# A change to a kernel

A Trainium2 kernel in Tile for eight cores. Each change is traced through the code before it is run; then its result is given, and at the end why.

## The inputs

From the reference program:

~~~python
D_MODEL = 1024
BATCH = 1
SEQ = 512
DEPTH = 2
CHUNK = 64
Q_BLOCK = 128
N_MIXERS = 3
D_FF = 2816
EPS = 1e-6
A_HEADS = 8
A_KV_HEADS = 2
A_GROUP = A_HEADS // A_KV_HEADS
A_HEAD_DIM = 128
IDX_HEADS = 8
IDX_DIM = 64
TOPK_MAX = 256
A_SIZES = (A_HEADS * A_HEAD_DIM, A_KV_HEADS * A_HEAD_DIM, A_KV_HEADS * A_HEAD_DIM, IDX_HEADS * IDX_DIM, IDX_DIM, IDX_HEADS)
B_HEADS = 8
B_HEAD_DIM = 128
B_SIZES = (B_HEADS * B_HEAD_DIM, B_HEADS * B_HEAD_DIM, B_HEADS * B_HEAD_DIM, B_HEADS, B_HEADS * B_HEAD_DIM)
C_HEADS = 4
C_KEY_DIM = D_MODEL // 2
C_VAL_DIM = D_MODEL
C_HK = C_KEY_DIM // C_HEADS
C_HV = C_VAL_DIM // C_HEADS
C_GATE_RANK = 16
C_GATE_TAU = 16.0
C_SIZES = (C_KEY_DIM, C_KEY_DIM, C_VAL_DIM, C_VAL_DIM, C_GATE_RANK)
N_A = len(range(0, DEPTH, N_MIXERS))
N_B = len(range(1, DEPTH, N_MIXERS))
N_C = len(range(2, DEPTH, N_MIXERS))
kernel_name = "hybrid_dsa_fox_gla_macaron_adaln"
_drawn_inputs = setup_float32
def setup_float32(seed: int = 0) -> dict:
    key = jax.random.key(0)
    ks = jax.random.split(key, 24)
    nrm = lambda k, shape, s: jax.random.normal(k, shape, jnp.float32) * s
    D = D_MODEL
    return {
        "x": nrm(ks[0], (BATCH, SEQ, D), 1.0),
        "c": nrm(ks[1], (BATCH, D), 1.0),
        "mod_w": nrm(ks[2], (DEPTH, D, 9 * D), 0.5 * D ** -0.5),
        "mod_b": nrm(ks[3], (DEPTH, 9 * D), 0.02),
        "ffn1_w_gu": nrm(ks[4], (DEPTH, D, 2 * D_FF), D ** -0.5),
        "ffn1_w_down": nrm(ks[5], (DEPTH, D_FF, D), D_FF ** -0.5),
        "ffn2_w_gu": nrm(ks[6], (DEPTH, D, 2 * D_FF), D ** -0.5),
        "ffn2_w_down": nrm(ks[7], (DEPTH, D_FF, D), D_FF ** -0.5),
        "post_gain": 1.0 + nrm(ks[8], (DEPTH, D), 0.02),
        "dsa_w_in": nrm(ks[9], (N_A, D, sum(A_SIZES)), D ** -0.5),
        "dsa_q_gain": 1.0 + nrm(ks[10], (N_A, A_HEAD_DIM), 0.02),
        "dsa_k_gain": 1.0 + nrm(ks[11], (N_A, A_HEAD_DIM), 0.02),
        "dsa_w_out": nrm(ks[12], (N_A, A_HEADS * A_HEAD_DIM, D), (A_HEADS * A_HEAD_DIM) ** -0.5),
        "fox_w_in": nrm(ks[13], (N_B, D, sum(B_SIZES)), D ** -0.5),
        "fox_f_bias": jax.random.uniform(ks[14], (N_B, B_HEADS), jnp.float32, 1.0, 4.0),
        "fox_q_gain": 1.0 + nrm(ks[15], (N_B, B_HEAD_DIM), 0.02),
        "fox_k_gain": 1.0 + nrm(ks[16], (N_B, B_HEAD_DIM), 0.02),
        "fox_w_out": nrm(ks[17], (N_B, B_HEADS * B_HEAD_DIM, D), (B_HEADS * B_HEAD_DIM) ** -0.5),
        "gla_w_in": nrm(ks[18], (N_C, D, sum(C_SIZES)), D ** -0.5),
        "gla_w_gate_up": nrm(ks[19], (N_C, C_GATE_RANK, C_KEY_DIM), C_GATE_RANK ** -0.5),
        "gla_b_gate": nrm(ks[20], (N_C, C_KEY_DIM), 0.1),
        "gla_o_gain": 1.0 + nrm(ks[21], (N_C, C_HV), 0.02),
        "gla_w_out": nrm(ks[22], (N_C, C_VAL_DIM, D), C_VAL_DIM ** -0.5),
    }
def setup_float32(seed=0):
    import zlib
    import numpy as np
    out = dict(_drawn_inputs(seed))
    spreads = {}
    factors = {'dsa_q_gain': 8.0, 'dsa_k_gain': 8.0, 'fox_q_gain': 21.596, 'fox_k_gain': 8.0}
    for name, (base, spread) in spreads.items():
        noise = np.random.default_rng([zlib.crc32(name.encode()), seed]).standard_normal(out[name].shape)
        drawn = base * np.exp(spread * noise) if base else spread * noise
        out[name] = __import__('jax').numpy.asarray(drawn.astype(out[name].dtype))
    for name, factor in factors.items():
        out[name] = (out[name] * factor).astype(out[name].dtype)
    return out
def setup_inputs():
    return {k: jnp.asarray(v).astype(jnp.bfloat16) for k, v in setup_float32(0).items()}
~~~

## The kernel

This version passes the check below.

~~~python
import numpy as np
import ml_dtypes
import concourse.bass as bass
from concourse import mybir
AX = ("core_a", "core_b", "hbm")
RG = [list(range(8))]
F32 = mybir.dt.float32
F16 = mybir.dt.float16
BF = mybir.dt.bfloat16
ACT = mybir.ActivationFunctionType
ALU = mybir.AluOpType
AXX = mybir.AxisListType.X
EPS = 1e-6
NEG = -1e30
L_A2A = 2.8
L_AG = 2.5
L_KK = 2.0
HOP = 0.13
FILL = 0.6
def input_shard_spec():
    return {
        "ffn1_w_down": (None, AX, None),
        "ffn2_w_down": (None, AX, None),
    }
class Clocked:
    log = []
    def __init__(self, engine, kind):
        self.engine, self.kind = engine, kind
    def __getattr__(self, name):
        f = getattr(self.engine, name)
        def call(out, *args, **kw):
            n = 1
            for ap in (out,) + (args[:1] if self.kind != "pe" and hasattr(args[0], "shape") else ()):
                m = 1
                for d in ap.shape[1:]:
                    m *= d
                n = max(n, m)
            if self.kind == "pe":
                fp32 = name == "matmul" and args[0].dtype == F32
                t = max(n, 12) * 0.00056 * (4 if fp32 else 1)
            elif self.kind == "act":
                t = 0.095 + n * 0.00083
            else:
                fast = name in ("tensor_copy", "tensor_scalar") and n > 64
                t = 0.065 + n * (0.0008 if fast else 0.00104)
            Clocked.log.append((self.kind, t))
            return f(out, *args, **kw)
        return call
class At:
    def __init__(self, t):
        self.t = t
POLL = object()
BULK = object()
def kernel(tc, ins, outs):
    nc = tc.nc
    out = outs[0]
    pid = nc.sync.partition_id()
    c_id = nc.inline_tensor(np.eye(128, dtype=np.float32).astype(ml_dtypes.bfloat16), name="c_id")
    tri = (np.arange(384)[None, :] >= np.arange(128)[:, None]).astype(ml_dtypes.bfloat16)
    c_tri = nc.inline_tensor(tri, name="c_tri")
    cm = np.where(np.arange(128)[None, :] <= np.arange(128)[:, None], 0.0, NEG).astype(ml_dtypes.bfloat16)
    c_cm = nc.inline_tensor(cm, name="c_cm")
    am = np.zeros((8, 32, 2, 512), np.float32)
    for c in range(8):
        for h in range(2):
            for t in range(32):
                tok = 256 * h + 32 * c + t
                am[c, t, h] = np.where(np.arange(512) < (tok // 64 + 1) * 64, 0.0, NEG)
    c_am = nc.inline_tensor(am.reshape(256, 1024).astype(ml_dtypes.bfloat16), name="c_am")
    ee = np.zeros((32, 4, 128), np.float32)
    for j in range(4):
        for i in range(32):
            ee[i, j, 32 * j + i] = 1.0
    c_ee = nc.inline_tensor(ee.reshape(32, 512).astype(ml_dtypes.bfloat16), name="c_ee")
    ii = np.zeros((128, 32), np.float32)
    ii[np.arange(128), np.arange(128) % 32] = 1.0
    c_ii = nc.inline_tensor(ii, name="c_ii")
    with tc.sbuf_pool(name="wt", bufs=1) as wt, \
            tc.sbuf_pool(name="st", bufs=1) as st, tc.sbuf_pool(name="wk", bufs=2) as wk, \
            tc.psum_pool(name="ps", bufs=2) as ps:
        nc.scalar.preload_act_table_set("natural_log_exp_and_others")
        epsc = st.tile([128, 1], F32, name="epsc")
        nc.vector.memset(epsc[:], EPS)
        rows = st.tile([32, 128], BF, name="rows")
        nc.vector.memset(rows[:], 0.0)
        nc.scalar.dma_start(out=rows[0:8, :], in_=ins["c"][0].rearrange("(k p) -> k p", p=128))
        ident_b = st.tile([128, 128], BF, name="ident_b")
        nc.scalar.dma_start(out=ident_b[:], in_=c_id[:, :])
        nc.scalar.dma_start(out=rows[8:24, :], in_=ins["post_gain"][:, :].rearrange("l (k p) -> (l k) p", p=128))
        for i, nm in enumerate(["dsa_q_gain", "dsa_k_gain", "fox_q_gain", "fox_k_gain"]):
            nc.scalar.dma_start(out=rows[24 + i:25 + i, :], in_=ins[nm][0:1, :])
        xr = wt.tile([64, 1024], BF, name="xr", tag="wo1")
        chain = []
        def load(dst, src, free=False, **kw):
            d = nc.sync.dma_start(out=dst, in_=src, **kw)
            if not free:
                if len(chain) >= 2:
                    tc.add_manual_dep(d.ins, chain[-2].ins.name,
                                      mybir.DependencyInfo(mybir.DependencyClass.Sync, mybir.DependencyReason.DATA),
                                      reason="bounded loads in flight")
                chain.append(d)
        mod_groups = [(0, 0, 3), (0, 24, 6), (1, 0, 9)]
        mod_t, mod_b = [], []
        def mod_load(gi):
            layer, t0, T = mod_groups[gi]
            t = wt.tile([128, 8, T * 128], BF, name=f"modw{gi}", tag=("sh8", "sh12", "sh18")[gi])
            src = ins["mod_w"][layer].rearrange("(k p) f -> p k f", p=128)
            n = (1, 4, 8)[gi]
            for i in range(n):
                ks = slice(8 // n * i, 8 // n * (i + 1))
                load(t[:, ks], src[:, ks, bass.ds(pid * (T * 128) + t0 * 128, T * 128)], free=gi == 0)
            b = st.tile([1, T * 128], BF, name=f"modb{gi}")
            load(b[:], ins["mod_b"][layer:layer + 1, bass.ds(pid * (T * 128) + t0 * 128, T * 128)], free=gi == 0)
            mod_t.append(t)
            mod_b.append(b)
        ffn_w = {}
        def ffn_load(layer, which):
            g = wt.tile([128, 8, 352], BF, name=f"wg{layer}{which}", tag="wg", bufs=2)
            u = wt.tile([128, 8, 352], BF, name=f"wu{layer}{which}", tag="wu", bufs=2)
            d = wt.tile([128, 3, 1024], BF, name=f"wd{layer}{which}", tag="wd", bufs=2)
            src = ins[f"ffn{which}_w_gu"][layer].rearrange("(k p) f -> p k f", p=128)
            for t, o in ((g, 0), (u, 2816)):
                for k in (0, 4):
                    load(t[:, k:k + 4], src[:, k:k + 4, bass.ds(pid * 352 + o, 352)])
            sd = ins[f"ffn{which}_w_down"][layer]
            load(d[:, 0:2, :], sd[0:256, :].rearrange("(k p) d -> p k d", p=128))
            load(d[:96, 2, :], sd[256:352, :])
            ffn_w[(layer, which)] = (g, u, d)
        for h in range(2):
            nc.sync.dma_start(out=xr[32 * h:32 * h + 32, :], in_=ins["x"][0][bass.ds(pid * 32 + 256 * h, 32), :])
        mod_load(0)
        ffn_load(0, 1)
        din = ins["dsa_w_in"][0].rearrange("(k p) f -> p k f", p=128)
        widx = wt.tile([128, 8, 584], BF, name="widx")
        wiw = st.tile([128, 8, 8], BF, name="wiw")
        for i in range(2):
            load(widx[:, 4 * i:4 * i + 4], din[:, 4 * i:4 * i + 4, 1536:2120])
        wdup = wt.tile([128, 8, 9, 2, 64], BF, name="wdup", tag="sh18")
        mod_load(1)
        am_b = st.tile([32, 2, 512], BF, name="am_b")
        load(am_b[:], c_am[bass.ds(pid * 32, 32), :].rearrange("p (h n) -> p h n", h=2))
        ii_f = st.tile([128, 32], F32, name="ii_f")
        load(ii_f[:], c_ii[:, :])
        wqkv = wt.tile([128, 3, 8, 128], BF, name="wqkv", tag="sh8")
        kv = nc.sync.snap((pid >> 2) * 128)
        load(wqkv[:, 0], din[:, :, bass.ds(pid * 128, 128)])
        load(wqkv[:, 1], din[:, :, bass.ds(kv + 1024, 128)])
        load(wqkv[:, 2], din[:, :, bass.ds(kv + 1280, 128)])
        ee_b = st.tile([32, 512], BF, name="ee_b")
        load(ee_b[:], c_ee[:, :])
        wo0 = wt.tile([128, 1, 1024], BF, name="wo0")
        load(wo0[:, 0], ins["dsa_w_out"][0][bass.ds(pid * 128, 128), :])
        ffn_load(0, 2)
        ffn_load(1, 1)
        ident = st.tile([128, 128], F16, name="ident")
        nc.vector.tensor_copy(ident[:], ident_b[:])
        ones_d = st.tile([128, 128], BF, name="ones_d")
        nc.vector.memset(ones_d[:], 1.0 / 1024)
        ones_h = st.tile([128, 128], BF, name="ones_h")
        nc.vector.memset(ones_h[:], 1.0 / 128)
        ones_64 = st.tile([128, 128], F16, name="ones_64")
        nc.vector.memset(ones_64[:], 1.0 / 64)
        one2 = st.tile([1, 2], F16, name="one2")
        nc.vector.memset(one2[:], 0.0)
        nc.vector.memset(one2[:, 0:1], 1.0)
        one1 = st.tile([1, 1], F32, name="one1")
        nc.vector.memset(one1[:], 1.0)
        PB = {"a": 2, "b": 2}
        cur = [0]
        def pt(shape, dt=F32, tag="a"):
            t = tag if tag == "b" else tag + str(cur[0])
            return ps.tile(shape, dt, name="ps_" + t, tag=t, bufs=PB[tag])
        oacc = ps.tile([128, 2, 256], F32, name="oacc", bufs=1)
        idle = ps.tile([128, 512], F32, name="idle", bufs=1)
        zeros = st.tile([128, 512], BF, name="zeros")
        nc.vector.memset(zeros[:], 0.0)
        PE, DV, AC = Clocked(nc.tensor, "pe"), Clocked(nc.vector, "dve"), Clocked(nc.scalar, "act")
        def own(shape, dt, name, bufs=1):
            return wk.tile(shape, dt, name=name + str(cur[0]), bufs=bufs)
        tri_b = cm_b = wf = wff = fb = wo1 = None
        def late_loads_fn():
            nonlocal tri_b, cm_b, wf, wff, fb, wo1
            mod_load(2)
            tri_b = st.tile([128, 384], BF, name="tri_b")
            load(tri_b[:], c_tri[:, :])
            cm_b = st.tile([128, 128], BF, name="cm_b")
            load(cm_b[:], c_cm[:, :])
            fin = ins["fox_w_in"][0].rearrange("(k p) f -> p k f", p=128)
            wf = wt.tile([128, 4, 8, 128], BF, name="wf", tag="sh8")
            for i, o in enumerate((2048, 1024, 0, 3080)):
                load(wf[:, i], fin[:, :, bass.ds(pid * 128 + o, 128)])
            wff = st.tile([128, 8], BF, name="wff")
            load(wff[:].unsqueeze(2), fin[:, :, bass.ds(pid + 3072, 1)], allow_slow_non_contiguous=True)
            fb = st.tile([128, 1], BF, name="fb")
            load(fb[:], ins["fox_f_bias"][0:1, bass.ds(pid, 1)].to_broadcast([128, 1]))
            wo1 = wt.tile([128, 1, 1024], BF, name="wo1", tag="wo1")
            load(wo1[:, 0], ins["fox_w_out"][0][bass.ds(pid * 128, 128), :])
            ffn_load(1, 2)
        cps = pt([128, 8], BF, "b")
        PE.transpose(cps[:], rows[0:8], ident_b[0:8, 0:8])
        ccol = st.tile([128, 8], F32, name="ccol")
        DV.tensor_copy(ccol[:], cps[:])
        condf = st.tile([128, 8], F32, name="condf")
        DV.tensor_scalar(condf[:], ccol[:], -40.0, None, ALU.max)
        AC.activation(condf[:], condf[:], ACT.Exp, scale=-1.0)
        DV.tensor_scalar(condf[:], condf[:], 1.0, None, ALU.add)
        DV.reciprocal(condf[:], condf[:])
        DV.tensor_tensor(condf[:], ccol[:], condf[:], ALU.mult)
        cond = st.tile([128, 8, 2], F16, name="cond")
        DV.tensor_copy(cond[:, :, 0], condf[:])
        DV.tensor_tensor(cond[:, :, 1], condf[:], cond[:, :, 0], ALU.subtract)
        xs = [st.tile([128, 8, 32], F32, name=f"xs{h}") for h in range(2)]
        xps = pt([128, 8, 64], BF, "b")
        for dt in range(8):
            PE.transpose(xps[:, dt, :], xr[:, 128 * dt:128 * dt + 128], ident_b[0:64, 0:64])
        for h in range(2):
            DV.tensor_copy(xs[h][:], xps[:, :, 32 * h:32 * h + 32])
        def allgather(dst, src, stream=None):
            with tc.collective(replica_groups=RG, shared_outs=[dst], sems=1, stream=stream) as cc:
                n = cc.remote_dma_broadcast_einops(dst, src, remote_sem=cc.sems[0], repeat="R p f -> S p R f")
                cc.wait_inc(cc.sems[0], n, acquire=[dst])
        def alltoall(dst, src, stream=None):
            with tc.collective(replica_groups=RG, shared_outs=[dst], sems=1, stream=stream) as cc:
                n = cc.remote_dma_broadcast_einops(dst, src, remote_sem=cc.sems[0], rearrange="R p S f -> S p R f")
                cc.wait_inc(cc.sems[0], n, acquire=[dst])
        mods = [[st.tile([128, 8], F32, name=f"mods{l}{j}") for j in range(9)] for l in range(2)]
        def mod_compute(gi):
            layer, t0, T = mod_groups[gi]
            p = pt([128, T, 2], F32, "b")
            for t in range(T):
                for k in range(8):
                    PE.matmul(p[:, t, :], mod_t[gi][:, k, 128 * t:128 * t + 128], cond[:, k, :],
                                     start=(k == 0), stop=False)
                PE.matmul(p[:, t, :], mod_b[gi][:, 128 * t:128 * t + 128], one2[:], start=False, stop=True)
            yield 0.0
            psb = wk.tile([128, T, 2], F32, name="modsb")
            DV.tensor_copy(psb[:], p[:])
            o = wk.tile([128, T], F32, name=f"modo{gi}", bufs=1)
            DV.tensor_tensor(o[:], psb[:, :, 0], psb[:, :, 1], ALU.add)
            g = st.tile([128, 8, T], F32, name=f"modg{gi}")
            allgather(g[:], o[:], "m")
            return g
        def mod_finish(gi, g):
            layer, t0, T = mod_groups[gi]
            gf = g[:].rearrange("p r t -> p (r t)")
            for j in range(t0 // 8, (t0 + 8 * T) // 8):
                s = gf[:, 8 * j - t0:8 * j - t0 + 8]
                m = mods[layer][j]
                if j in (1, 4, 7):
                    DV.tensor_scalar(m[:], s, 1.0, None, ALU.add)
                elif j in (2, 8):
                    DV.tensor_scalar(m[:], s, 0.5, None, ALU.mult)
                else:
                    DV.tensor_copy(m[:], s)
        def mcol(layer, j, dt):
            return mods[layer][j][:, dt:dt + 1]
        def mvec(layer, j):
            return mods[layer][j][:].unsqueeze(2).to_broadcast([128, 8, 32])
        def rstd(src):
            sq = own([128, 8, 32], BF, name="sq")
            AC.activation(sq[:], src, ACT.Square)
            yield 0.0
            ms = pt([128, 32], F32, "b")
            for dt in range(8):
                PE.matmul(ms[:], ones_d[:], sq[:, dt, :], start=(dt == 0), stop=(dt == 7))
            yield 0.0
            r = own([128, 32], F32, name="rstd")
            rq = wk.tile([128, 32], F32, name="rq")
            AC.activation(rq[:], ms[:], ACT.Ln, bias=epsc[:])
            AC.activation(r[:], rq[:], ACT.Exp, scale=-0.5)
            yield 0.0
            return r
        def bc_r(r):
            return r[:].unsqueeze(1).to_broadcast([128, 8, 32])
        def norm_mod(layer, j, h, split=False):
            t = own([128, 8, 32], F32, name="nt")
            DV.tensor_tensor(t[:], xs[h][:], mvec(layer, j + 1), ALU.mult)
            yield None
            r = yield from rstd(xs[h][:])
            t2 = wk.tile([128, 8, 32], F32, name="nt2")
            DV.tensor_tensor(t2[:], t[:], bc_r(r), ALU.mult)
            hown = own([128, 8, 32], F16, name="hown")
            lo = None
            if not split:
                DV.tensor_tensor(hown[:], t2[:], mvec(layer, j), ALU.add)
            else:
                hf = wk.tile([128, 8, 32], F32, name="hf", bufs=1)
                lo = own([128, 8, 32], F16, name="hlo")
                DV.tensor_tensor(hf[:], t2[:], mvec(layer, j), ALU.add)
                DV.tensor_copy(hown[:], hf[:])
                DV.tensor_tensor(lo[:], hf[:], hown[:], ALU.subtract)
            G = own([128, 8, 256], F16, name="G", bufs=2)
            allgather(G[:], hown[:].rearrange("p a b -> p (a b)"), h)
            return G, hown, lo
        def gview(G, dt):
            return G[:].rearrange("p r (a b) -> p r a b", a=8)[:, :, dt, :]
        def rb(ap):
            return ap.rearrange("p (r b) -> p r b", r=8)
        def logistic(dst, src):
            AC.activation(dst, src, ACT.Exp, scale=-1.0)
            AC.activation(dst, dst, ACT.Ln, bias=1.0)
            AC.activation(dst, dst, ACT.Exp, scale=-1.0)
        def down_rs(layer, j_gate, h, d, rhs):
            send = own([128, 8, 8, 32], F16, name="send")
            def evac(pair, p):
                for q in range(2):
                    dt = 2 * pair + q
                    dst = send[:, :, dt, :]
                    src = p[:, q].rearrange("p (s b) -> p s b", s=8)
                    if q == 0:
                        AC.activation(dst, src, ACT.Copy, scale=mcol(layer, j_gate, dt))
                    else:
                        DV.tensor_scalar(dst, src, mcol(layer, j_gate, dt), None, ALU.mult)
            last = None
            for pair in range(4):
                yield BULK
                p = pt([128, 2, 256], F32, "a")
                for q in range(2):
                    dt = 2 * pair + q
                    for ft, (a, m) in enumerate(rhs):
                        PE.matmul(p[:, q], d[:m, ft, 128 * dt:128 * dt + 128], a,
                                  start=(ft == 0), stop=(ft == len(rhs) - 1))
                end = yield None
                if last:
                    yield At(last[2])
                    evac(*last[:2])
                    yield None
                last = (pair, p, end)
            yield At(last[2])
            evac(*last[:2])
            recv = own([128, 8, 256], F16, name="recv")
            alltoall(recv[:], send[:].rearrange("p s a b -> p s (a b)"), h)
            yield L_A2A
            acc = pt([128, 256], F32, "b")
            for r in range(8):
                PE.matmul(acc[:], ident[:], recv[:, r, :], start=(r == 0), stop=(r == 7))
            yield 0.0
            xv = xs[h][:].rearrange("p a b -> p (a b)")
            DV.tensor_tensor(xv, xv, acc[:], ALU.add)
            yield 0.0
        def ffn(layer, which, h, G, j_gate):
            g, u, d = ffn_w[(layer, which)]
            rhs = []
            def gate(p, aT, m):
                gx = own([128, 256], F32, name="gx")
                DV.tensor_scalar(gx[:m], p[:m, 0, :], -40.0, None, ALU.max)
                w2 = own([128, 256], F32, name="gu")
                DV.tensor_tensor(w2[:m], gx[:m], p[:m, 1, :], ALU.mult)
                s = own([128, 256], F32, name="silu")
                logistic(s[:m], gx[:m])
                yield 0.0
                DV.tensor_tensor(aT[:m, :], w2[:m], s[:m], ALU.mult)
            last = None
            for ft in range(3):
                m = 128 if ft < 2 else 96
                yield BULK
                aT = own([128, 256], F16, name=f"aT{ft}_")
                p = pt([128, 2, 256], F32, "a")
                for w_i, w in enumerate((g, u)):
                    for k in range(8):
                        PE.matmul(rb(p[:m, w_i, :]), w[:, k, 128 * ft:128 * ft + m], gview(G, k),
                                  start=(k == 0), stop=(k == 7))
                end = yield None
                if last:
                    yield At(last[3])
                    yield from gate(*last[:3])
                    yield None
                last = (p, aT, m, end)
                rhs.append((aT[:m, :], m))
            yield At(last[3])
            yield from gate(*last[:3])
            yield 0.0
            yield from down_rs(layer, j_gate, h, d, rhs)
        def proj(w, G):
            p = pt([128, 256], F32, "a")
            for k in range(8):
                PE.matmul(rb(p[:]), w[:, k, :], gview(G, k), start=(k == 0), stop=(k == 7))
            return p
        def headnorm_a(p):
            sq = own([128, 256], BF, name="hsq", bufs=2)
            AC.activation(sq[:], p[:], ACT.Square)
            return sq
        def headnorm_b(p, sq, gain, o):
            ms = pt([128, 256], F32, "b")
            PE.matmul(ms[:], ones_h[:], sq[:], start=True, stop=True)
            yield 0.0
            r = own([128, 256], F32, name="hr")
            AC.activation(r[:], ms[:], ACT.Ln, bias=epsc[:])
            AC.activation(r[:], r[:], ACT.Exp, scale=-0.5)
            yield 0.0
            DV.scalar_tensor_tensor(o, p[:], gain, r[:], ALU.mult, ALU.mult)
        def qkv(wq, wk_, wv, G, h, gq, gk, qn, knv):
            yield BULK
            pq = proj(wq, G)
            end = yield None
            yield BULK
            pk = proj(wk_, G)
            endk = yield None
            yield At(end)
            sq = headnorm_a(pq)
            yield 0.0
            yield from headnorm_b(pq, sq, gq, qn)
            yield BULK
            pv = proj(wv, G)
            endv = yield None
            yield At(endk)
            sk = headnorm_a(pk)
            yield 0.0
            yield from headnorm_b(pk, sk, gk, knv)
            yield At(endv)
            vf = own([128, 256], F16, name="vf")
            DV.tensor_copy(vf[:], pv[:])
            yield 0.0
            vp = pt([128, 2, 128], F16, "b")
            for b in range(2):
                PE.transpose(vp[:, b, :], vf[:, 128 * b:128 * b + 128], ident[:])
            yield 0.0
            vT = st.tile([128, 2, 128], F16, name=f"vT{h}")
            DV.tensor_copy(vT[:], vp[:])
            yield 0.0
            return vT
        def softmax(i, S):
            n = 128 * (i + 1)
            nm = own([128, 1], F32, name="nm")
            DV.tensor_reduce(nm[:], S[:, 0:n], AXX, ALU.max, negate=True)
            yield 0.0
            P = own([128, 512], F16, name="P", bufs=2)
            sm = own([128, 1], F32, name="sm", bufs=2)
            AC.activation(P[:, 0:n], S[:, 0:n], ACT.Exp, bias=nm[:], accum_out=sm[:])
            return P, sm
        def pv_apply(i, P, sm, vTs, oT):
            rs = own([128, 1], F32, name="rs")
            DV.reciprocal(rs[:], sm[:])
            dg = own([128, 128], F16, name="dg")
            DV.tensor_scalar(dg[:], ident[:], rs[:], None, ALU.mult)
            yield 0.0
            pp = pt([128, 4, 128], F32, "a")
            for kt in range(i + 1):
                PE.matmul(pp[:, kt, :], P[:, 128 * kt:128 * kt + 128], dg[:], start=True, stop=True)
            yield 0.0
            PT = own([128, 4, 128], F16, name="PT")
            DV.tensor_copy(PT[:, 0:i + 1, :], pp[:, 0:i + 1, :])
            yield 0.0
            for kt in range(i + 1):
                PE.matmul(oT[:, 128 * (i % 2):128 * (i % 2) + 128], vTs[kt // 2][:, kt % 2, :], PT[:, kt, :], start=(kt == 0), stop=(kt == i))
            yield 0.0
        def attend(h, logits, vTs):
            oT = oacc[:, h]
            sms = []
            for b in range(2):
                S = pt([128, 512], F32, "a")
                i = 2 * h + b
                logits(S, b, 128 * (i + 1))
                sms.append((i, S, (yield None)))
            for b in range(2):
                i, S, end = sms[b]
                yield At(end)
                sms[b] = yield from softmax(i, S)
                yield 0.0
            for b in range(2):
                yield from pv_apply(2 * h + b, *sms[b], vTs, oT)
            return oT
        def dup_index_weights():
            for k in range(0, 8, 2):
                for cp in range(2):
                    DV.tensor_copy(wdup[:, k:k + 2, :, cp, :], widx[:, k:k + 2, 0:576].rearrange("p k (h d) -> p k h d", d=64))
                yield 0.3
            DV.tensor_copy(wiw[:], widx[:, :, 576:584])
        kn0 = st.tile([128, 512], F16, name="kn0")
        D = {"KK": {}, "vT": {}}
        def dsa(h):
            nk = 256 * (h + 1)
            G, hi, lo = yield from norm_mod(0, 3, h, split=True)
            hl = own([128, 8, 2, 32], F16, name="hl")
            AC.copy(hl[:, :, 0, :], hi[:])
            DV.tensor_copy(hl[:, :, 1, :], lo[:])
            yield 0.0
            kp = pt([128, 2, 32], F32, "b")
            for k in range(8):
                PE.matmul(kp[:].rearrange("p a b -> p (a b)"), wdup[:, k, 8].rearrange("p a b -> p (a b)"), hl[:, k].rearrange("p a b -> p (a b)"), start=(k == 0), stop=(k == 7))
            yield 0.0
            kf = own([128, 32], F32, name="kf")
            DV.tensor_copy(kf[:], kp[:, 1, :])
            DV.tensor_tensor(kf[:], kf[:], kp[:, 0, :], ALU.add)
            kk = own([128, 2, 32], F16, name="kk")
            DV.tensor_copy(kk[:, 0, :], kf[:])
            DV.tensor_tensor(kk[:, 1, :], kf[:], kk[:, 0, :], ALU.subtract)
            KK = st.tile([128, 8, 64], F16, name=f"KK{h}")
            allgather(KK[:], kk[:].rearrange("p a b -> p (a b)"), ("k", h))
            def landed():
                yield 0.8 + L_KK
                D["KK"][h] = KK
            spawn(landed())
            yield None
            qp = pt([128, 8, 2, 32], F32, "a")
            for hd in range(8):
                if hd % 4 == 0:
                    yield BULK
                for k in range(8):
                    PE.matmul(qp[:, hd].rearrange("p a b -> p (a b)"), wdup[:, k, hd].rearrange("p a b -> p (a b)"), hl[:, k].rearrange("p a b -> p (a b)"), start=(k == 0), stop=(k == 7))
                if hd % 4 == 3:
                    yield None
            wps = pt([128, 2], F32, "b")
            for q in range(4):
                n = 0
                for k in range(8):
                    for s in (hi, lo):
                        PE.matmul(wps[32 * q:32 * q + 32, :], s[:, k, :],
                                         wiw[:, k].rearrange("p (g t) -> p g t", t=4)[:, :, q],
                                         start=(n == 0), stop=(n == 15))
                        n += 1
            yield 0.0
            qf = own([128, 8, 32], F32, name="qf")
            AC.copy(qf[:], qp[:, :, 1, :])
            yield 0.0
            DV.tensor_tensor(qf[:], qf[:], qp[:, :, 0, :], ALU.add)
            iq = own([128, 8, 32], F16, name="iq")
            DV.tensor_copy(iq[:], qf[:])
            DV.tensor_tensor(iq[64:128], qf[64:128], iq[64:128], ALU.subtract)
            iw = own([128, 2], F32, name="iw")
            DV.tensor_scalar(iw[:], wps[:], 8 ** -0.5 * 64 ** -0.5, None, ALU.mult)
            yield 0.0
            while h not in D["KK"] or 0 not in D["KK"]:
                yield POLL
            sp = pt([32, 512], F32, "a")
            for g in range(2):
                dp = pt([128, 512], F32, "a")
                for kh in range(h + 1):
                    kview = D["KK"][kh][:].rearrange("p r (z b) -> p r z b", z=2)
                    for z in range(2):
                        PE.matmul(rb(dp[:, 256 * kh:256 * kh + 256]), iq[:, 4 * g:4 * g + 4, :].rearrange("p a b -> p (a b)"),
                                         kview[:, :, z, :], start=(z == 0), stop=(z == 1))
                yield 0.0
                rl = own([128, 512], F32, name="rl")
                DV.tensor_scalar(rl[:, 0:nk], dp[:, 0:nk], 0.0, iw[:, g:g + 1], ALU.max, ALU.mult)
                yield 0.0
                PE.matmul(sp[:, 0:nk], ii_f[:], rl[:, 0:nk], start=(g == 0), stop=(g == 1))
            yield 0.0
            work = [own([32, nk], F32, name=f"tk{i}_") for i in range(2)]
            DV.tensor_tensor(work[0][:, 0:nk], sp[:, 0:nk], am_b[:, h, 0:nk], ALU.add)
            yield 0.0
            qn = st.tile([128, 256], F16, name=f"qn{h}")
            def select():
                cur = 0
                for it in range(16):
                    m8 = wk.tile([32, 8], F32, name="m8")
                    DV.max(m8[:], work[cur][:, 0:nk])
                    yield 0.0
                    DV.match_replace(work[1 - cur][:, 0:nk], m8[:], work[cur][:, 0:nk], -3e38)
                    yield 0.0
                    cur = 1 - cur
                bias = own([32, 512], BF, name="tkbias")
                t = own([32, 512], F32, name="rl")
                DV.tensor_scalar(t[:, 0:nk], work[cur][:, 0:nk], -2e38, NEG, ALU.is_gt, ALU.mult)
                DV.tensor_tensor(bias[:, 0:nk], t[:, 0:nk], am_b[:, h, 0:nk], ALU.min)
                MB = wk.tile([32, 8, nk], BF, name=f"MB{h}", bufs=1)
                allgather(MB[:], bias[:, 0:nk], h)
                yield L_KK + 0.4 * h
                return MB
            def project():
                D["vT"][h] = yield from qkv(wqkv[:, 0], wqkv[:, 1], wqkv[:, 2], G, h, qgs[:, 0:1], cols[:, 25:26], qn[:],
                                            kn0[:, 256 * h:256 * h + 256])
            spawn(project())
            MB = yield from select()
            while h not in D["vT"] or 0 not in D["vT"]:
                yield POLL
            def logits(S, b, n):
                PE.matmul(S[:, 0:n], qn[:, 128 * b:128 * b + 128], kn0[:, 0:n], start=True, stop=False)
                for j in range(4):
                    PE.matmul(S[:, 0:n], ee_b[:, 128 * j:128 * j + 128], MB[:, 4 * b + j, 0:n], start=False, stop=(j == 3))
            oT = yield from attend(h, logits, D["vT"])
            o = own([128, 256], F16, name="o")
            DV.tensor_copy(o[:], oT)
            yield 0.0
            yield from down_rs(0, 5, h, wo0, [(o[:], 128)])
        kn1 = st.tile([128, 512], F16, name="kn1")
        ncum = st.tile([128, 512], F16, name="ncum")
        X = {"vT": {}, "nh": {}, "cum": {}}
        def fox(h):
            G, _, _ = yield from norm_mod(1, 3, h)
            yield L_AG
            yield BULK
            zp = pt([1, 256], F32, "b")
            for k in range(8):
                PE.matmul(rb(zp[:]), wff[:, k:k + 1], gview(G, k), start=(k == 0), stop=(k == 7))
            yield 0.0
            zr = own([1, 256], F32, name="zr")
            AC.copy(zr[:], zp[:])
            yield None
            qn = st.tile([128, 256], F16, name=f"qn{h}")
            def forget():
                zt = pt([128, 2], F32, "b")
                for b in range(2):
                    PE.matmul(zt[:, b:b + 1], zr[:, 128 * b:128 * b + 128], one1[:], start=True, stop=True)
                yield 0.0
                z = own([128, 2], F32, name="fz")
                DV.tensor_tensor(z[:], zt[:], fb[:].to_broadcast([128, 2]), ALU.add)
                a = own([128, 2], F32, name="fa")
                DV.scalar_tensor_tensor(a[:], z[:], -1.0, z[:], ALU.mult, ALU.max)
                yield 0.0
                AC.activation(a[:], a[:], ACT.Exp, scale=-1.0)
                AC.activation(a[:], a[:], ACT.Ln, bias=1.0)
                DV.tensor_scalar(z[:], z[:], 0.0, None, ALU.min)
                yield 0.0
                nlf = own([128, 2], F32, name="nlf")
                DV.tensor_tensor(nlf[:], a[:], z[:], ALU.subtract)
                nh = st.tile([128, 2, 2], F16, name=f"nh{h}")
                DV.tensor_copy(nh[:, 0, :], nlf[:])
                DV.tensor_tensor(nh[:, 1, :], nlf[:], nh[:, 0, :], ALU.subtract)
                X["nh"][h] = nh
                yield 0.0
                while 0 not in X["nh"]:
                    yield POLL
                cp = pt([128, 256], F32, "b")
                terms = [(X["nh"][0], tt, slice(0, 256), slice(128, 384)) for tt in range(2)] if h else []
                terms += [(nh, 0, slice(0, 256), slice(0, 256)), (nh, 1, slice(128, 256), slice(0, 128))]
                for ti, (src, tt, oc, tcs) in enumerate(terms):
                    for s in range(2):
                        PE.matmul(cp[:, oc], src[:, s, tt:tt + 1].to_broadcast([128, 128]), tri_b[:, tcs],
                                         start=(ti == 0 and s == 0), stop=(ti == len(terms) - 1 and s == 1))
                yield 0.0
                nv = ncum[:, 256 * h:256 * h + 256]
                DV.tensor_copy(nv, cp[:])
                DV.tensor_tensor(nv[64:128], cp[64:128], nv[64:128], ALU.subtract)
                yield 0.0
                X["cum"][h] = 1
            spawn(forget())
            X["vT"][h] = yield from qkv(wf[:, 2], wf[:, 1], wf[:, 0], G, h, qgs[:, 1:2], cols[:, 27:28], qn[:],
                                        kn1[:, 256 * h:256 * h + 256])
            yield BULK
            pg = proj(wf[:, 3], G)
            yield 0.0
            sg = own([128, 256], F32, name="sg")
            DV.tensor_scalar(sg[:], pg[:], -40.0, None, ALU.max)
            yield 0.0
            logistic(sg[:], sg[:])
            yield None
            while 0 not in X["vT"] or h not in X["cum"]:
                yield POLL
            def logits(S, b, n):
                PE.matmul(S[:, 0:n], qn[:, 128 * b:128 * b + 128], kn1[:, 0:n], start=True, stop=False)
                PE.matmul(S[:, 0:n], ones_64[:], ncum[:, 0:n], start=False, stop=False)
                PE.matmul(S[:, n - 128:n], ident_b[:], cm_b[:], start=False, stop=True)
            oT = yield from attend(h, logits, X["vT"])
            o = own([128, 256], F16, name="o")
            DV.tensor_tensor(o[:], oT, sg[:], ALU.mult)
            yield 0.0
            yield from down_rs(1, 5, h, wo1, [(o[:], 128)])
        def post(layer, h):
            pg = cols[:, 8 + 8 * layer:16 + 8 * layer].unsqueeze(2).to_broadcast([128, 8, 32])
            t = own([128, 8, 32], F32, name="nt")
            DV.tensor_tensor(t[:], xs[h][:], pg, ALU.mult)
            r = yield from rstd(xs[h][:])
            dst = xs[h] if layer == 0 else own([128, 8, 32], BF, name="xb")
            DV.tensor_tensor(dst[:], t[:], bc_r(r), ALU.mult)
            yield 0.0
            return dst
        def final(h):
            xb = yield from post(1, h)
            op = pt([32, 8, 128], BF, "b")
            for dt in range(8):
                PE.transpose(op[:, dt, :], xb[:, dt], ident_b[:])
            yield 0.0
            ob = wk.tile([32, 1024], BF, name="ob", bufs=1)
            DV.tensor_copy(ob[:], op[:].rearrange("p a b -> p (a b)"))
            full = wt.tile([32, 8, 1024], BF, name="full", tag="sh18")
            allgather(full[:], ob[:], h)
            nc.sync.dma_start(out=out[0, 256 * h:256 * h + 256, :].rearrange("(r i) d -> i r d", r=8), in_=full[:])
            yield 0.0
        live = []
        free = {"pe": 0.0, "dve": 0.0, "act": 0.0}
        class Stream:
            def __init__(self, gen, h, ready):
                self.gen, self.h, self.ready, self.send, self.rank, self.bulk = gen, h, ready, None, len(order), False
                order.append(self)
        order = []
        active = [None]
        def spawn(gen):
            live.append(Stream(gen, cur[0], active[0].end))
        def advance(s):
            gap = s.ready - free["pe"]
            if gap > 0.5:
                for _ in range(min(int(gap * FILL / 0.22), 40)):
                    nc.tensor.matmul(idle[:], zeros[:, 0:128], zeros[:], start=True, stop=True)
                free["pe"] = s.ready
            cur[0] = s.h
            active[0] = s
            s.end = s.ready
            Clocked.log.clear()
            try:
                y = s.gen.send(s.send)
            except StopIteration:
                live.remove(s)
                y = None
            t, kind = s.ready, None
            for e, d in Clocked.log:
                if kind not in (None, e):
                    t += HOP
                t = max(t, free[e]) + d
                free[e] = t
                kind = e
            s.send = s.end = t
            s.bulk = y is BULK
            if y is POLL:
                s.ready = t + 0.2
            elif isinstance(y, At):
                s.ready = max(s.ready, y.t)
            elif y is not None and y is not BULK:
                s.ready = t + (HOP if kind else 0.0) + y
        def drive(gen):
            while True:
                try:
                    next(gen)
                except StopIteration as e:
                    return e.value
        def run():
            while live:
                advance(min(live, key=lambda s: (max(s.ready, free["pe"] if s.bulk else 0.0), s.rank)))
        M = {}
        def mod_stream():
            yield 4.0
            yield from dup_index_weights()
            yield At(12.5)
            g = yield from mod_compute(1)
            yield L_KK
            mod_finish(1, g)
            M[1] = 1
            while ("mixed", 1) not in M:
                yield POLL
            late_loads_fn()
            yield 12.0
            g = yield from mod_compute(2)
            yield L_KK
            mod_finish(2, g)
            M[2] = 1
        def stream(h):
            yield from ffn(0, 1, h, first[h], 2)
            while 1 not in M:
                yield POLL
            yield from dsa(h)
            M["mixed", h] = 1
            G, _, _ = yield from norm_mod(0, 6, h)
            yield L_AG
            yield from ffn(0, 2, h, G, 8)
            yield from post(0, h)
            while 2 not in M:
                yield POLL
            G, _, _ = yield from norm_mod(1, 0, h)
            yield L_AG
            yield from ffn(1, 1, h, G, 2)
            yield from fox(h)
            G, _, _ = yield from norm_mod(1, 6, h)
            yield L_AG
            yield from ffn(1, 2, h, G, 8)
            yield from final(h)
        ET = mybir.EngineType
        with tc.manual_schedule(engines={ET.PE, ET.DVE, ET.Activation}):
            first = []
            for h in range(2):
                cur[0] = h
                r = drive(rstd(xs[h][:]))
                hown = own([128, 8, 32], F16, name="hown")
                DV.tensor_tensor(hown[:], xs[h][:], bc_r(r), ALU.mult)
                G = own([128, 8, 256], F16, name="G", bufs=2)
                allgather(G[:], hown[:].rearrange("p a b -> p (a b)"), h)
                first.append(G)
            mg = drive(mod_compute(0))
            mod_finish(0, mg)
            for h in range(2):
                for dt in range(8):
                    v = gview(first[h], dt)
                    if dt % 2:
                        AC.activation(v, v, ACT.Identity, scale=mcol(0, 1, dt), bias=mcol(0, 0, dt))
                    else:
                        DV.tensor_scalar(v, v, mcol(0, 1, dt), mcol(0, 0, dt), ALU.mult, ALU.add)
            cps2 = pt([128, 32], BF, "b")
            PE.transpose(cps2[:], rows[:], ident_b[0:32, 0:32])
            cols = st.tile([128, 32], F32, name="cols")
            DV.tensor_copy(cols[:], cps2[:])
            qgs = st.tile([128, 2], F32, name="qgs")
            DV.tensor_scalar(qgs[:, 0:1], cols[:, 24:25], 128 ** -0.5, None, ALU.mult)
            DV.tensor_scalar(qgs[:, 1:2], cols[:, 26:27], 128 ** -0.5, None, ALU.mult)
            free.update(pe=0.0, dve=0.0, act=0.0)
            for h, gen in enumerate((stream(0), stream(1), mod_stream())):
                live.append(Stream(gen, min(h, 1), 0.0))
            run()
~~~

## The check

Each version is built for the chip and then run in the instruction-level simulator with its race detector on. The run must end, and the outputs must be finite and agree with the reference within bounds. A version can fail by a data race, a semaphore race, a deadlock, NaN or inf, wrong values, a read of memory that it has not written, or a refusal by the build. The simulator fills memory that was never written with NaN and refuses most reads of bytes that still belong to an earlier tile. Tile gives a tile its slot at its first write; tiles of one tag take their slots in the order in which the code first writes them, while other ready work may be reordered; a deadlock over slots is found when the kernel is built.

## Change 1, to the kernel above

~~~diff
--- before.py
+++ after.py
@@ -60,21 +60,30 @@
     c_tri = nc.inline_tensor(tri, name="c_tri")
     cm = np.where(np.arange(128)[None, :] <= np.arange(128)[:, None], 0.0, NEG).astype(ml_dtypes.bfloat16)
     c_cm = nc.inline_tensor(cm, name="c_cm")
-    am = np.zeros((8, 32, 2, 512), np.float32)
+    am = np.zeros((8, 4, 32, 2, 128), np.float32)
     for c in range(8):
         for h in range(2):
             for t in range(32):
                 tok = 256 * h + 32 * c + t
-                am[c, t, h] = np.where(np.arange(512) < (tok // 64 + 1) * 64, 0.0, NEG)
-    c_am = nc.inline_tensor(am.reshape(256, 1024).astype(ml_dtypes.bfloat16), name="c_am")
-    ee = np.zeros((32, 4, 128), np.float32)
+                ok = np.arange(512) < (tok // 64 + 1) * 64
+                am[c, :, t, h] = np.where(ok, 0.0, NEG).reshape(4, 128)
+    am[:, 1:2, :, 0] *= -1
+    am[:, 2:4, :, 1] *= -1
+    c_am = nc.inline_tensor(am.reshape(1024, 256).astype(ml_dtypes.bfloat16), name="c_am")
+    ee = np.zeros((128, 4, 128), np.float32)
     for j in range(4):
-        for i in range(32):
-            ee[i, j, 32 * j + i] = 1.0
-    c_ee = nc.inline_tensor(ee.reshape(32, 512).astype(ml_dtypes.bfloat16), name="c_ee")
-    ii = np.zeros((128, 32), np.float32)
-    ii[np.arange(128), np.arange(128) % 32] = 1.0
-    c_ii = nc.inline_tensor(ii, name="c_ii")
+        for i in range(128):
+            ee[i, j, 32 * j + i % 32] = -NEG
+    c_ee = nc.inline_tensor(ee.reshape(128, 512).astype(ml_dtypes.bfloat16), name="c_ee")
+    quad, row = np.arange(128) // 32, np.arange(128) % 32
+    fc = np.zeros((128, 292), np.float32)
+    fc[:, 0:32] = row[:, None] == np.arange(32)[None, :]
+    same = (row[:, None] == row[None, :]).astype(np.float32)
+    fc[:, 32:160] = -same
+    fc[:, 160:288] = -same * (quad[:, None] < quad[None, :])
+    fc[:, 288] = np.where(quad >= 1, -1.0, 1.0)
+    fc[:, 289] = np.where(quad >= 2, -1.0, 1.0)
+    c_fc = nc.inline_tensor(fc, name="c_fc")
     with tc.sbuf_pool(name="wt", bufs=1) as wt, \
             tc.sbuf_pool(name="st", bufs=1) as st, tc.sbuf_pool(name="wk", bufs=2) as wk, \
             tc.psum_pool(name="ps", bufs=2) as ps:
@@ -137,16 +146,17 @@
             load(widx[:, 4 * i:4 * i + 4], din[:, 4 * i:4 * i + 4, 1536:2120])
         wdup = wt.tile([128, 8, 9, 2, 64], BF, name="wdup", tag="sh18")
         mod_load(1)
-        am_b = st.tile([32, 2, 512], BF, name="am_b")
-        load(am_b[:], c_am[bass.ds(pid * 32, 32), :].rearrange("p (h n) -> p h n", h=2))
-        ii_f = st.tile([128, 32], F32, name="ii_f")
-        load(ii_f[:], c_ii[:, :])
+        am_b = st.tile([128, 2, 128], BF, name="am_b")
+        load(am_b[:], c_am[bass.ds(pid * 128, 128), :].rearrange("p (h n) -> p h n", h=2))
+        fc_f = st.tile([128, 292], F32, name="fc_f")
+        load(fc_f[:], c_fc[:, :])
+        ii_f = fc_f[:, 0:32]
         wqkv = wt.tile([128, 3, 8, 128], BF, name="wqkv", tag="sh8")
         kv = nc.sync.snap((pid >> 2) * 128)
         load(wqkv[:, 0], din[:, :, bass.ds(pid * 128, 128)])
         load(wqkv[:, 1], din[:, :, bass.ds(kv + 1024, 128)])
         load(wqkv[:, 2], din[:, :, bass.ds(kv + 1280, 128)])
-        ee_b = st.tile([32, 512], BF, name="ee_b")
+        ee_b = st.tile([128, 512], BF, name="ee_b")
         load(ee_b[:], c_ee[:, :])
         wo0 = wt.tile([128, 1, 1024], BF, name="wo0")
         load(wo0[:, 0], ins["dsa_w_out"][0][bass.ds(pid * 128, 128), :])
@@ -470,6 +480,9 @@
         D = {"KK": {}, "vT": {}}
         def dsa(h):
             nk = 256 * (h + 1)
+            nq = nk // 128
+            np_ = 32 * nq
+            half = np_ // 2
             G, hi, lo = yield from norm_mod(0, 3, h, split=True)
             hl = own([128, 8, 2, 32], F16, name="hl")
             AC.copy(hl[:, :, 0, :], hi[:])
@@ -522,7 +535,8 @@
             yield 0.0
             while h not in D["KK"] or 0 not in D["KK"]:
                 yield POLL
-            sp = pt([32, 512], F32, "a")
+            sp = pt([128, 128], F32, "a")
+            rls = []
             for g in range(2):
                 dp = pt([128, 512], F32, "a")
                 for kh in range(h + 1):
@@ -531,31 +545,82 @@
                         PE.matmul(rb(dp[:, 256 * kh:256 * kh + 256]), iq[:, 4 * g:4 * g + 4, :].rearrange("p a b -> p (a b)"),
                                          kview[:, :, z, :], start=(z == 0), stop=(z == 1))
                 yield 0.0
-                rl = own([128, 512], F32, name="rl")
+                rl = own([128, nk], F32, name="rl", bufs=2)
                 DV.tensor_scalar(rl[:, 0:nk], dp[:, 0:nk], 0.0, iw[:, g:g + 1], ALU.max, ALU.mult)
-                yield 0.0
-                PE.matmul(sp[:, 0:nk], ii_f[:], rl[:, 0:nk], start=(g == 0), stop=(g == 1))
-            yield 0.0
-            work = [own([32, nk], F32, name=f"tk{i}_") for i in range(2)]
-            DV.tensor_tensor(work[0][:, 0:nk], sp[:, 0:nk], am_b[:, h, 0:nk], ALU.add)
-            yield 0.0
+                rls.append(rl)
+                yield 0.0
+            for q in range(nq):
+                for g in range(2):
+                    PE.matmul(sp[32 * q:32 * q + 32], ii_f, rls[g][:, 128 * q:128 * q + 128], start=(g == 0), stop=(g == 1))
+            yield 0.0
+            sgn = fc_f[0:np_, 288 + h:289 + h]
+            work = [own([128, 128], F32, name=f"tk{i}_") for i in range(2)]
+            score = own([128, 128], F32, name="tks")
+            DV.scalar_tensor_tensor(work[0][:np_], sp[:np_], sgn, am_b[:np_, h, :], ALU.mult, ALU.add)
+            yield 0.0
+            AC.activation(score[:np_], work[0][:np_], ACT.Copy, scale=sgn)
+            yield None
             qn = st.tile([128, 256], F16, name=f"qn{h}")
             def select():
-                cur = 0
+                srt = own([128, 128], F32, name="tko")
+                w = work[0]
                 for it in range(16):
-                    m8 = wk.tile([32, 8], F32, name="m8")
-                    DV.max(m8[:], work[cur][:, 0:nk])
+                    DV.max(srt[:np_, 8 * it:8 * it + 8], w[:np_])
                     yield 0.0
-                    DV.match_replace(work[1 - cur][:, 0:nk], m8[:], work[cur][:, 0:nk], -3e38)
+                    if it < 15:
+                        DV.match_replace(work[1][:np_], srt[:np_, 8 * it:8 * it + 8], w[:np_], -3e38)
+                        yield 0.0
+                    w = work[1]
+                up = work[1]
+                DV.tensor_scalar(up[:half], srt[half:np_], -1.0, None, ALU.mult)
+                yield 0.0
+                m = work[0]
+                DV.tensor_tensor(m[:half], srt[:half], up[:half], ALU.max)
+                yield 0.0
+                if h:
+                    DV.tensor_scalar(up[:half], m[:half], fc_f[0:half, 288:289], None, ALU.mult)
                     yield 0.0
-                    cur = 1 - cur
-                bias = own([32, 512], BF, name="tkbias")
-                t = own([32, 512], F32, name="rl")
-                DV.tensor_scalar(t[:, 0:nk], work[cur][:, 0:nk], -2e38, NEG, ALU.is_gt, ALU.mult)
-                DV.tensor_tensor(bias[:, 0:nk], t[:, 0:nk], am_b[:, h, 0:nk], ALU.min)
-                MB = wk.tile([32, 8, nk], BF, name=f"MB{h}", bufs=1)
-                allgather(MB[:], bias[:, 0:nk], h)
-                yield L_KK + 0.4 * h
+                    a, b = up, m
+                    for k in (64, 32, 16, 8, 4, 2, 1):
+                        va, vb = (t[:half].rearrange("p (g z k) -> p g z k", z=2, k=k) for t in (a, b))
+                        DV.tensor_tensor(vb[:, :, 0, :], va[:, :, 0, :], va[:, :, 1, :], ALU.max)
+                        DV.tensor_tensor(vb[:, :, 1, :], va[:, :, 0, :], va[:, :, 1, :], ALU.min)
+                        yield 0.0
+                        a, b = b, a
+                    DV.tensor_scalar(b[0:32], a[32:64], -1.0, None, ALU.mult)
+                    yield 0.0
+                    m = srt
+                    DV.tensor_tensor(m[0:32], a[0:32], b[0:32], ALU.max)
+                    yield 0.0
+                t0 = own([32, 1], F32, name="tkt")
+                DV.tensor_reduce(t0[:], m[0:32], AXX, ALU.min)
+                yield 0.0
+                thr = own([128, 1], F32, name="thr")
+                for q in range(nq):
+                    DV.tensor_scalar(thr[32 * q:32 * q + 32], t0[:], 0.9 * NEG, None, ALU.max)
+                yield 0.0
+                gt, eq, pre = work[0], work[1], srt
+                cnt = own([128, 2], F32, name="cnt")
+                DV.tensor_scalar(eq[:np_], score[:np_], thr[:np_], 0.0, ALU.is_equal, ALU.add, accum_out=cnt[:np_, 1:2])
+                DV.tensor_scalar(gt[:np_], score[:np_], thr[:np_], 0.0, ALU.is_gt, ALU.add, accum_out=cnt[:np_, 0:1])
+                yield 0.0
+                bp = pt([128, 1], F32, "b")
+                for i in range(2):
+                    PE.matmul(bp[:np_], fc_f[0:np_, 32 + 128 * i:32 + 128 * i + np_], cnt[:np_, i:i + 1], start=(i == 0), stop=(i == 1))
+                e = yield None
+                DV.tensor_tensor_scan(pre[:np_], eq[:np_], eq[:np_], 0.0, ALU.add, ALU.max)
+                e2 = yield None
+                yield At(max(e, e2))
+                room = own([128, 1], F32, name="room")
+                DV.tensor_scalar(room[:np_], bp[:np_], 128.5, None, ALU.add)
+                yield 0.0
+                DV.scalar_tensor_tensor(pre[:np_], pre[:np_], room[:np_], eq[:np_], ALU.is_le, ALU.mult)
+                yield 0.0
+                bias = own([128, 128], BF, name="tkbias")
+                DV.scalar_tensor_tensor(bias[:np_], pre[:np_], -1.0, gt[:np_], ALU.add, ALU.add)
+                MB = wk.tile([np_, 8, 128], BF, name=f"MB{h}", bufs=1)
+                allgather(MB[:], bias[:np_], h)
+                yield L_KK + 0.2 * h
                 return MB
             def project():
                 D["vT"][h] = yield from qkv(wqkv[:, 0], wqkv[:, 1], wqkv[:, 2], G, h, qgs[:, 0:1], cols[:, 25:26], qn[:],
@@ -566,8 +631,11 @@
                 yield POLL
             def logits(S, b, n):
                 PE.matmul(S[:, 0:n], qn[:, 128 * b:128 * b + 128], kn0[:, 0:n], start=True, stop=False)
-                for j in range(4):
-                    PE.matmul(S[:, 0:n], ee_b[:, 128 * j:128 * j + 128], MB[:, 4 * b + j, 0:n], start=False, stop=(j == 3))
+                for q in range(n // 128):
+                    qs = slice(32 * q, 32 * q + 32)
+                    for j in range(4):
+                        PE.matmul(S[:, 128 * q:128 * q + 128], ee_b[qs, 128 * j:128 * j + 128], MB[qs, 4 * b + j, :],
+                                  start=False, stop=(q == n // 128 - 1 and j == 3))
             oT = yield from attend(h, logits, D["vT"])
             o = own([128, 256], F16, name="o")
             DV.tensor_copy(o[:], oT)
~~~

### Trace

1. The hunks in order.
   - Constants: `c_am` becomes 1024×256 with some signs flipped. `c_ee` becomes 128×512 with value 1e30. `c_ii` becomes `c_fc` [128, 292].
   - Loads: `am_b` [128,2,128], `fc_f` [128,292] with `ii_f` a slice of it, and `ee_b` [128,512].
   - `dsa` gains `nq`, `np_`, `half`.
   - Score: `sp` [128,128] in tag "a", `rl` with bufs=2, and new `work`, `score`, `sgn`.
   - `select()`: a sort per 128-key block, a merge, a threshold, counts in `bp` (tag "b"), and `MB` [np_,8,128].
   - `logits`: K=32 matmuls over `qs` slices into `S`.

2. Constants. Row 128c+32q+t of `c_am` holds core c, block q, token t; columns are (h, n). `bass.ds(pid * 128, 128)` takes the core's own rows. For h=0 block 1 is flipped, for h=1 blocks 2 and 3. Columns 288 and 289 of `fc` carry the same signs, and `sgn` is column 288+h. On a flipped block `work[0]` = -score + 1e30 where masked. The Copy by `sgn` restores the score, masked entries becoming about -1e30. The encodings agree.

3. Score tiles. Tag "a" for this h has two slots. First writes run `dp` for g=0, `dp` for g=1, then `sp`. `sp` needs the slot of the first `dp`, whose only reader is the first `rl` write, emitted earlier. Both `rl` tiles live at once and bufs=2 holds them. No slot cycle.
   - `sp[32 * q:32 * q + 32]` with K=128 and M=32 uses column tile 32q. At h=1, q runs 0 to 3.
   - A `start` there clears the bank's bits only in quadrant q, by the Trainium skill's PSUM page, which also allows different column tiles in one bank. The g=1 matmul then adds in its own quadrant. This closes.

4. Sort. Trip 0 reads `work[0]`, writes `srt[:, 0:8]`, and replaces into `work[1]`. Trip 1 reads and writes `work[1]` in place. Trip 15 writes `srt[:, 120:128]` with no replace. After 15 replacements 120 of 128 entries are gone, so the last `max` sees 8 real values, all above -3e38. Is the in-place replace unsafe? Source and destination are the same elements at the same addresses, so the partial-overlap hazard does not apply. `score` is made by ScalarE from `work[0]` before `m = work[0]` is rewritten, an ordering Tile tracks by access.

5. Merge. At h=0, half=32: `up[0:32]` = -`srt[32:64]` is ascending and `srt[0:32]` descending, so their maximum holds the top 128 of 256. At h=1, half=64 pairs blocks 0 with 2 and 1 with 3.
   - Multiplying by column 288 negates rows 32–63. Seven stages, k=64 to 1, write from `a` into the other tile `b`, never onto their source.
   - After seven swaps `a` is `work[0]` and `b` is `work[1]`. `b[0:32] = -a[32:64]` is ascending, and the maximum into `srt[0:32]` is the top 128 of 512.
   - Every two-input instruction starts both inputs at partition 0; only one-input copies shift quadrants. The two-quadrant hang condition is not met.

6. Threshold and ties. `t0` is the 128th value. `thr` is written for every q below `nq`, and clamping at 0.9·NEG excludes masked keys on short rows.
   - If the accumulator reduces by the second op, `cnt` holds the counts; the Trainium skill does not say which op it uses.
   - `bp[m]` = -(all greater counts) - (equal counts of earlier blocks). `room` is that plus 128.5.
   - The scan gives an inclusive count, max(state+eq, eq). Equal keys are kept up to `room`.
   - `bias` is (kept - 1) + gt: 0 for selected, -1 for others. Times 1e30 it is the old bias.

7. Could `bp` block tag "b", two slots shared by all streams? `yield None` leaves `s.ready` unchanged, so the scan follows at once and the window to `room` is short. By then this half's projection has normally long used its tiles. The other half holds about one "b" tile at a time. A cycle needs a third holder, and `mod_stream` waits for `("mixed", 1)`. No cycle is seen, though the exact modelled times are not worked out.

8. `MB`. The send is `bias[:np_]`, 64 or 128 partitions, all written by the last `scalar_tensor_tensor`. At h=0, i=1, `logits` reads q=0,1, rows 0–63 of a 64-row tile. At h=1, i=2 reads q=0..2. Nothing is out of range. Values are right: `ee_b[qs, 128j + 32j + i]` puts row i of rank 4b+j on output row 32j+i.

9. Row tiles in `logits`. Operands `ee_b[qs, ...]` and `MB[qs, 4 * b + j, :]` have K=32 starting at partition 32q. By the TensorE page the start partition picks the row tile: q=0 uses row group 0, q=1 row group 32, and so on. The output `S[:, 128 * q:128 * q + 128]` spans all four quadrants, and every q lies in the one bank of `S`, [128,512] F32. The old code had one row tile here, `ee_b` of 32 rows at partition 0.
   - At i=1: the matmul with q=0, j=3 is followed directly by q=1, j=0. They have different row groups, the same bank, the same quadrants and 128 fp32 columns each.
   - Does queue order protect them? The TensorE page says matmuls in different row groups run concurrently, starts about 4 ns apart. In-order completion does not keep their writes apart.
   - The PSUM page says different row tiles may not access one bank at the same time, that software must synchronise them, and that a pair in one bank × quadrant raised `PSUM_COLLISION` at four or more columns.
   - Do disjoint columns help? No: the rule is by bank × quadrant, not by address.
   - Does Tile add a wait? Two TensorE instructions into one bank get queue order only, which is stated as insufficient across row tiles. No wait is printed between them.
   The pair meets with nothing separating it. At i=3 there are three such boundaries.

10. Other matmuls with small K. `bp` has K=64 or 128 from partition 0 with both terms on the same rows. `ii_f` has K=128. Neither adds a second row tile to a bank.

11. Weighing. The selection arithmetic holds, shapes and slots close, and no unwritten bytes are read. The one fault found is step 9: TensorE writes from different row tiles into the bank of `S`, first met at h=0, b=1 in `attend`. By the stated rules it is present on every schedule. What stays uncertain is whether the check models row-tile concurrency; if it treats TensorE as strictly serial, the values come out right. The forecast is a PSUM bank conflict, with a substantial chance of a pass.

Verdict before the run: it fails with a data race (chance of passing: 42 in 100).

### Result

The version failed with a data race.

~~~text
concourse.bass_interp.WorkerRaceCondition: Worker process crashed during simulation: 1 (exit code 1), 2 (exit code 1), 3 (exit code 1), 4 (exit code 1), 5 (exit code 1), 6 (exit code 1), 7 (exit code 1)
Worker 1 raised bass_rust.PsumBankConflict: PSUM bank conflict (core 0): PE WRITE(ps_a0_1356) and the earlier PE WRITE(ps_a0_1356) both use PSUM bank 5, partitions 0-31, and nothing orders them: the earlier instruction is PE instruction #1334 and engine PE is only synchronized with PE instructions through #1302. PSUM collision: two Tensor Engine matmuls from different row tiles (stationary operands at SBUF partitions 0 and 32, tiling mode 32x128) write the same PSUM bank quadrant (partitions 0-127 and 0-127) without ordering. The PE array runs different row tiles of one tiling mode concurrentl [cut]
Prior Instruction I-1361 :  PE Matmult out=[dt.float32@ps_a0_1356_set:[[512, 128], [1, 128]]] in=[dt.bfloat16@MB0_1334_set+896:[[1024, 32], [1, 128]], dt.bfloat16@ee_b_157_set+384:[[512, 32], [1, 128]]] start_tensor_calc=False stop_tensor_calc=False tile_size=(32, 128) tile_position=(0, 0) ldweights=False  layer=timed_kernel
Current Instruction I-1362 :  PE Matmult out=[dt.float32@ps_a0_1356_set+128:[[512, 128], [1, 128]]] in=[dt.bfloat16@MB0_1334_set+33280:[[1024, 32], [1, 128]], dt.bfloat16@ee_b_157_set+16384:[[512, 32], [1, 128]]] start_tensor_calc=False stop_tensor_calc=False tile_size=(32, 128) tile_position=(32, 0) ldweights=False  layer=timed_kernel
Prior Instruction Traceback:
File "kernel.py", line 854, in kernel
run()
File "kernel.py", line 786, in run
advance(min(live, key=lambda s: (max(s.ready, free["pe"] if s.bulk else 0.0), s.rank)))
File "kernel.py", line 759, in advance
y = s.gen.send(s.send)
~~~

## Trying a fix

Step 9 found this fault. I-1361 (offset `+896`, slot 7) is q=0, j=3 and I-1362 (`+33280`, partition 32, slot 4) is q=1, j=0, both at b=1 in bank 5. Zero-padded selectors let every q contract from partition 0, in one row tile.

~~~diff
--- before.py
+++ after.py
@@ -71,9 +71,8 @@
     am[:, 2:4, :, 1] *= -1
     c_am = nc.inline_tensor(am.reshape(1024, 256).astype(ml_dtypes.bfloat16), name="c_am")
-    ee = np.zeros((128, 4, 128), np.float32)
-    for j in range(4):
-        for i in range(128):
-            ee[i, j, 32 * j + i % 32] = -NEG
-    c_ee = nc.inline_tensor(ee.reshape(128, 512).astype(ml_dtypes.bfloat16), name="c_ee")
+    ee = np.zeros((128, 608), np.float32)
+    for i in range(128):
+        ee[i, 96 + 128 * (i // 32) + i % 32] = -NEG
+    c_ee = nc.inline_tensor(ee.astype(ml_dtypes.bfloat16), name="c_ee")
     quad, row = np.arange(128) // 32, np.arange(128) % 32
     fc = np.zeros((128, 292), np.float32)
@@ -157,5 +156,5 @@
         load(wqkv[:, 1], din[:, :, bass.ds(kv + 1024, 128)])
         load(wqkv[:, 2], din[:, :, bass.ds(kv + 1280, 128)])
-        ee_b = st.tile([128, 512], BF, name="ee_b")
+        ee_b = st.tile([128, 608], BF, name="ee_b")
         load(ee_b[:], c_ee[:, :])
         wo0 = wt.tile([128, 1, 1024], BF, name="wo0")
@@ -633,7 +632,7 @@
                 PE.matmul(S[:, 0:n], qn[:, 128 * b:128 * b + 128], kn0[:, 0:n], start=True, stop=False)
                 for q in range(n // 128):
-                    qs = slice(32 * q, 32 * q + 32)
                     for j in range(4):
-                        PE.matmul(S[:, 128 * q:128 * q + 128], ee_b[qs, 128 * j:128 * j + 128], MB[qs, 4 * b + j, :],
+                        o = 96 + 128 * q - 32 * j
+                        PE.matmul(S[:, 128 * q:128 * q + 128], ee_b[0:np_, o:o + 128], MB[:, 4 * b + j, :],
                                   start=False, stop=(q == n // 128 - 1 and j == 3))
             oT = yield from attend(h, logits, D["vT"])
~~~

The window at 96 + 128q - 32j puts row 32q+i on output row 32j+i and holds zeros for every other block, so the values stay the same and all operands start at partition 0. All 64 or 128 rows of `MB` are written and finite. `ee_b` grows by 192 bytes per partition, which should fit. The untested h=1 merge and the accumulator's reduce op remain; a pass is likely. Chance of passing: 82 in 100.

The patched version passed the check.

The pass confirms the repair and, in the simulator, carries the h=1 path to its end, which the first run did not do; the patched version was not run on a chip. The patch cures the fault: every selector matmul now starts at partition 0, and no wait is added. It gives up the 32-row contraction, now 64 or 128 rows of which all but 32 meet only zeros, and 192 bytes per partition. `sp` needs no mending: its matmuls share one row tile.

## Why change 1 failed

The deciding rule is in the message and in the Trainium skill's PSUM page: TensorE writes from different row tiles of one tiling mode may not meet in one bank × quadrant unordered. Queue order is no cure.

In the kernel before the change `ee_b` had 32 rows, so every selector matmul sat in the row tile at partition 0.

The rule is the chip's too: the page measures error 1004 for such pairs at four or more columns, and here each writes 128. This kernel on a chip: not run.

The trace in hindsight. The forecast was right. Step 9 decided it: it named q=0, j=3 followed by q=1, j=0 at i=1, the pair the operand offsets give, and step 11 placed it at h=0, b=1. Recounted, these hold: three boundaries at i=3, 120 of 128 entries replaced, seven merge stages ending with `a` as `work[0]`.

The result settles step 11's doubt: the checker does model concurrent row tiles. Step 6's accumulator operation and step 7's view that no "b" slot cycle arises were left open or not worked out in full. The patched version keeps both pieces of code and passed. That shows outputs within the bounds, not which operation the accumulator uses: counts that are too low only make `room` larger, and where no keys tie at the threshold the same keys are kept. A slot cycle would have been found when the kernel was built. Step 7 named no second fault.

To carry over. When a change splits a matmul's contraction into partition slices, take the row tile from each operand's start partition and check that no two writes from different row tiles of one tiling mode meet in one PSUM bank and quadrant, even in disjoint columns, unless something beyond queue order separates them. A zero-padded selector contracted from partition 0 keeps them in one row tile.
